# A change to a kernel

A Trainium2 kernel in raw Bass. Each change is traced through the code before it is run; then its result is given, and at the end why.

## The inputs

From the reference program:

~~~python
D_MODEL = 1024
BATCH = 1
SEQ = 256
DEPTH = 2
CTX_LEN = 256
GRID_W = 64
N_HEADS = 8
HEAD_DIM = 64
ATT_W = N_HEADS * HEAD_DIM
WIN_ROWS = 8
WIN_COLS = 16
HY_W = 512
HY_ORDER = 2
HY_SHORT = 3
HY_EMB = 33
HY_BANDS = (HY_EMB - 1) // 2
HY_FILT = 64
HY_DECAY_TARGET = 1e-2
HY_FAST_PCT = 0.3
HY_SLOW_PCT = 1.5
HY_MAX_DECAY = math.log(HY_DECAY_TARGET) / HY_FAST_PCT
HY_MIN_DECAY = math.log(HY_DECAY_TARGET) / HY_SLOW_PCT
HY_DECAY_SHIFT = 0.05
PROJ_W = 3 * ATT_W + 3 * HY_W + 2 * D_MODEL
D_FF = 2816
N_EXPERTS = 8
TOP_K = 2
N_DENSE = (DEPTH + 1) // 2
N_MOE = DEPTH // 2
N_MOD = 6
EPS = 1e-6
kernel_name = "hybrid_na_hyena_moe_dit_block"
_drawn_inputs = setup_inputs
def setup_inputs(seed: int = 0) -> dict:
    key = jax.random.key(seed)
    ks = jax.random.split(key, 32)
    f32 = jnp.float32
    def nrm(k, shape, s):
        return s * jax.random.normal(k, shape, f32)
    D = D_MODEL
    return {
        'x': nrm(ks[0], (BATCH, SEQ, D), 1.0),
        'c': nrm(ks[1], (BATCH, D), 1.0),
        'ctx': nrm(ks[2], (BATCH, CTX_LEN, D), 1.0),
        'c_ctx': nrm(ks[3], (D,), 1.0),
        'w_mod': nrm(ks[4], (DEPTH, D, N_MOD * D), 0.5 * D ** -0.5),
        'b_mod': nrm(ks[5], (DEPTH, N_MOD * D), 0.02),
        'norm1_g': 1.0 + nrm(ks[6], (DEPTH, D), 0.02),
        'norm2_g': 1.0 + nrm(ks[7], (DEPTH, D), 0.02),
        'w_in': nrm(ks[8], (DEPTH, D, PROJ_W), D ** -0.5),
        'rpb': nrm(ks[9], (DEPTH, N_HEADS, 2 * WIN_ROWS - 1, 2 * WIN_COLS - 1), 0.1),
        'hy_conv_w': nrm(ks[10], (DEPTH, HY_SHORT, 3 * HY_W), HY_SHORT ** -0.5),
        'hy_conv_b': nrm(ks[11], (DEPTH, 3 * HY_W), 0.02),
        'hy_w1': nrm(ks[12], (DEPTH, HY_EMB, HY_FILT), HY_EMB ** -0.5),
        'hy_b1': nrm(ks[13], (DEPTH, HY_FILT), 0.1),
        'hy_w2': nrm(ks[14], (DEPTH, HY_FILT, HY_FILT), HY_FILT ** -0.5),
        'hy_b2': nrm(ks[15], (DEPTH, HY_FILT), 0.1),
        'hy_w3': nrm(ks[16], (DEPTH, HY_FILT, HY_ORDER * HY_W), 0.05 * HY_FILT ** -0.5),
        'hy_freq': 1.0 + nrm(ks[17], (DEPTH, 2, HY_FILT), 0.02),
        'hy_bias': nrm(ks[18], (DEPTH, HY_ORDER, HY_W), 0.5),
        'w_pa': nrm(ks[19], (DEPTH, ATT_W, D), ATT_W ** -0.5),
        'w_pb': nrm(ks[20], (DEPTH, HY_W, D), HY_W ** -0.5),
        'w_o': nrm(ks[21], (DEPTH, D, D), D ** -0.5),
        'ffn_w1': nrm(ks[22], (N_DENSE, D, D_FF), D ** -0.5),
        'ffn_w3': nrm(ks[23], (N_DENSE, D, D_FF), D ** -0.5),
        'ffn_w2': nrm(ks[24], (N_DENSE, D_FF, D), D_FF ** -0.5),
        'moe_router': nrm(ks[25], (N_MOE, D, N_EXPERTS), D ** -0.5),
        'moe_w1': nrm(ks[26], (N_MOE, N_EXPERTS, D, D_FF), D ** -0.5),
        'moe_w3': nrm(ks[27], (N_MOE, N_EXPERTS, D, D_FF), D ** -0.5),
        'moe_w2': nrm(ks[28], (N_MOE, N_EXPERTS, D_FF, D), D_FF ** -0.5),
        'final_g': 1.0 + nrm(ks[29], (D,), 0.02),
    }
def setup_inputs(seed=0):
    import zlib
    import numpy as np
    out = dict(_drawn_inputs(seed))
    spreads = {}
    factors = {'norm1_g': 6.966,
     'norm2_g': 15.917,
     'rpb': 48.185,
     'hy_conv_b': 8.0,
     'hy_b1': 3.435,
     'hy_b2': 2.899,
     'hy_freq': 8.0,
     'final_g': 8.87}
    for name, (base, spread) in spreads.items():
        noise = np.random.default_rng([zlib.crc32(name.encode()), seed]).standard_normal(out[name].shape)
        drawn = base * np.exp(spread * noise) if base else spread * noise
        out[name] = __import__('jax').numpy.asarray(drawn.astype(out[name].dtype))
    for name, factor in factors.items():
        out[name] = (out[name] * factor).astype(out[name].dtype)
    return out
~~~

## The kernel

This version passes the check below. Parts that the changes do not touch are left out, as marked.

~~~python
import math
from contextlib import ExitStack
import numpy as np
import concourse.bass as bass
from concourse import mybir
F32 = mybir.dt.float32
R32 = mybir.dt.float32r
U32 = mybir.dt.uint32
ALU = mybir.AluOpType
ACT = mybir.ActivationFunctionType
AX = mybir.AxisListType.X
P = 128
D = 1024
DK = D // P
L = 256
TOK = 2 * L
# ... lines 17 to 25 left out
BLK = 256
# ... lines 27 to 37 left out
SMALL = (("cc", 2 * DK), ("ident", P), ("b_mod", 96), ("norm1_g", 2 * DK), ("norm2_g", 2 * DK),
# ... lines 39 to 42 left out
MOD_U, U_U, QKV_U, MERGE_U, WO_U, UP_U, DOWN_U = 24, 6, 6, 16, 4, 22, 16
MRING = 4
# ... lines 45 to 50 stand in the diff
CAP, GRP = 96, 32
ROUNDS = 3
FF_W = (256, 256, 192)
UNIT_KB = 8
SLOTS_KB = (48, 56, 64, 72, 80, 88, 96, 108, 116, 163, 171, 0, 8, 16)
# ... lines 56 to 80 left out
def build(nc, t, out):
    base, n_units = unit_bases()
    top = ExitStack()
    with top:
        def sem(name):
            return top.enter_context(nc.semaphore(name))
        def sb(stack, name, shape, dt=F32):
            return stack.enter_context(nc.sbuf_tensor(name, shape, dt))
        X = sb(top, "x_residual", [P, DK, TOK])
# ... lines 90 to 95 left out
        ident = part_of("ident")
# ... lines 97 to 104 left out
        ones = sb(top, "ones", [P, P])
        eps = sb(top, "eps", [P, 1])
        unused = sb(top, "unused", [P, 1])
        svec = sb(top, "svec", [P, DK, P // MRING])
# ... lines 109 to 113 left out
        sq = sb(top, "squares", [P, 2, TOK])
        act1 = sb(top, "filter_act", [P, L])
        PS = top.enter_context(nc.psum_tensor("psum", [P, 8, 512], F32))
# ... lines 117 to 121 left out
        mring = sb(m1, "mod_units", [P, MRING, 2048])
# ... lines 123 to 141 left out
        def mod_rows(l, i):
            return mrow if l or 2 <= i < LATE_TRIP else mrow0[:]
# ... lines 144 to 187 left out
        ering = [at(f"expert_units{n}", kb, [P, 2048]) for n, kb in enumerate(SLOTS_KB)]
# ... lines 189 to 223 left out
        evac = sem("evac")
        dve_chain = sem("dve_chain")
# ... lines 226 to 231 stand in the diff
        setup_done = sem("setup_done")
        f_pe, f_po, f_ac, f_dv = (sem("f_" + s) for s in ("pe", "po", "ac", "dv"))
        n_sq, n_pe, n_rt = sem("n_sq"), sem("n_pe"), sem("n_rt")
# ... lines 235 to 257 left out
        z_d, z_yh, z_yl, z_c = (sem("z_" + s) for s in ("down", "yh", "yl", "copy"))
        e_y0, e_y3, e_yh, e_yl = (sem("e_" + s) for s in ("y0", "y3", "yh", "yl"))
# ... lines 260 to 265 stand in the diff
                return mslots_late[n][:]
            if n < MRING - 1:
                return mslots[n][:]
            return mslot1[:] if i == 1 else mslot2[:]
# ... lines 270 to 280 left out
        pooled = [0, 6, 6, 6, 0, 0]
        adds_before = [sum(c - 1 for c in pooled[:q] if c) for q in range(6)]
# ... lines 283 to 292 left out
            return sum(GATHER_STEPS) * g + sum(GATHER_STEPS[:i])
        def gather_out(i, j):
# ... lines 295 to 300 stand in the diff
            return PS[:, bank + r // 2, r % 2 * BLK:r % 2 * BLK + w]
        block = top.enter_context(nc.Block())
        @block.sync
        def _(sp):
            def load(u, s, dst, src):
                sp.dma_start(dst, src).then_inc(raw_in[s], 16)
            def free(u):
                if not isinstance(u, int) or u >= 2:
                    sp.wait_ge(lo_done, u - 1)
# ... lines 310 to 313 left out
            def mod_load(i, n):
                into = m0_in if i else m_in
                sp.dma_start(mslot(0, i, n), unit(t["w_mod"][0], MRING * i + n)).then_inc(into[n], 16)
            for l in range(2):
                b = base[l]
                if l == 0:
                    sp.dma_start(mlp[:], t["mlp"]).then_inc(mlp_in, 16)
                    sp.dma_start(X[:, 0:4, :], t["x_all"][:, 0:4, :]).then_inc(x_in[0], 16)
                    sp.dma_start(X[:, 4:DK, :], t["x_all"][:, 4:DK, :]).then_inc(x_in[1], 16)
                    sp.dma_start(fw3s[0], t["hy_w3"]).then_inc(tap_in[0], 16)
                    sp.dma_start(decays[0][:], t["decay"]).then_inc(tap_in[0], 16)
                    sp.dma_start(dftks[0][:], t["dftk"]).then_inc(tap_in[0], 16)
                    for i in range(2):
                        for n in range(MRING):
# ... lines 328 to 330 left out
                    for u in range(2, U_U):
                        for n in range(MRING if u < LATE_TRIP else 0):
                            sp.wait_ge(md_pe, MRING * (u - 1) + n + 1)
                            if u == 2 and n == MRING - 1:
                                sp.wait_ge(f_dv, 4)
# ... lines 336 to 338 left out
                else:
                    with sp.Fori(0, U_U // 2) as i:
                        for s in range(2):
                            free(b["u"] + 2 * i + s)
                            sp.wait_ge(n_pe, 8 * 2 + pooled[2])
                            load(0, s, raw[:, s, :], unit(t["w_in"][l], 2 * i + (OFF_U // BLK + s)))
                with sp.Fori(0, QKV_U // 2) as i:
# ... lines 346 to 354 left out
                for n in range(WO_U):
                    if n == 2 and l == 0:
                        sp.wait_ge(unit_done, b["wo"])
                        sp.wait_ge(m_sum, 4)
                        for m in range(MRING):
                            mod_load(LATE_TRIP, m)
                    free(b["wo"] + n)
                    load(0, n % 2, raw[:, n % 2, :], unit(t["w_o"][l], n))
                if l == 0:
                    with sp.Fori(0, NB) as i:
# ... lines 365 to 370 left out
                            load(0, s, raw[:, s, 0:11 * P], unit(t["ffn_w2"], 2 * i + s))
                    with sp.Fori(0, DK) as i:
# ... lines 373 to 384 stand in the diff
                        if kind == "down":
                            into, src = ering[n % RING][:], t["moe_w2"][e, 4 * r + u]
                        elif r < 2:
                            into, src = ering[n % RING][:], t["moe_" + kind][e, 4 * r + u]
                        else:
                            into, src = ering[n % RING][:, 0:8 * FF_W[2]], t["moe_" + kind + "_rest"][e, u]
                        sp.dma_start(into, src).then_inc(e_in[n % RING], 16)
            experts(0)
            sp.wait_ge(flag_ready, 1)
            with sp.If(sp.value_load(overi[0:1, 0:1], min_val=0, max_val=1) == 1):
                experts(1)
                experts(2)
            for i in range(4):
                sp.wait_ge(o_ready, 2 * i + 2)
                sp.dma_start(out[2 * i * P:(2 * i + 2) * P].rearrange("(k p) t -> p k t", p=P),
                             X[:, 2 * i:2 * i + 2, L:TOK]).then_inc(out_done, 16)
            sp.wait_ge(out_done, 64)
        @block.gpsimd
        def _(pool):
# ... lines 404 to 409 left out
            def square_add(q, k):
                c0 = norm_c0[q]
                pool.wait_ge(n_sq, 8 * q + k + 1)
                if k == 1 and q > 1:
                    pool.wait_ge(n_pe, 8 * q)
                if k > 1:
                    pool.wait_ge(n_add, adds_before[q] + k - 1)
                one = sq[:, 0, c0:TOK] if k == 1 else square_sum(q)
                nc.gpsimd.tensor_tensor(square_sum(q), one, sq[:, k % 2, c0:TOK], ALU.add).then_inc(n_add, 1)
            def mod1_loads(i):
                for n in range(MRING):
                    pool.wait_ge(md_pe, MOD_U + MRING * i + n - MRING + 1)
                    load(mring[:, n, :], t["w_mod"][1][MRING * i + n], m1_in[n])
            for l in range(2):
                if l == 1:
                    load(decays[1][:], t["decay"], tap_in[1])
# ... lines 426 to 438 stand in the diff
                pool.wait_ge(y_lo, (2 if l == 0 else 3))
                load(mask[:], t["mask"], bias_in)
                load(bias[:], t["rpb"][l], bias_in)
                for k in range(1, pooled[2 * l + 1]):
                    square_add(2 * l + 1, k)
# ... lines 444 to 447 left out
        def _(act):
            A = nc.scalar.activation
            def hi(u, s, half, n=2048):
# ... lines 451 to 453 left out
                A(WH[:, s, 0:n], raw[:, s, 0:n], ACT.Copy).then_inc(hi_done, 1)
            def gate_hi(u, i, j):
# ... lines 456 to 461 left out
                A(to, of, ACT.Copy).then_inc(hi_done if j else half_hi, 1)
            def ahead_loop(b, i, stride, n):
                u0 = b + n + 2
# ... lines 465 to 470 stand in the diff
                    act.wait_ge(n_pe, 8 * q + k - 1)
                slot = k % 2
                A(sq[:, slot, c0:TOK], X[:, k, c0:TOK], ACT.Square).then_inc(n_sq, 1)
            def root_table():
                A(unused[:], eps[:, 0:1], ACT.Sqrt)
            def norm_root(q):
                c0 = norm_c0[q]
                act.wait_ge(n_pe, 8 * q + 8)
                A(rs[:, c0:TOK], PS[:, 0 if q >= 4 else 7, c0:TOK], ACT.Sqrt, bias=eps[:, 0:1], scale=1.0 / D).then_inc(n_rt, 1)
            def norm_hi(q, shift, hh, first=0, count=2 * DK):
# ... lines 481 to 483 left out
                for j in range(first, min(first + count, len(todo))):
# ... lines 485 to 488 left out
                    A(dst, sq[:, it % 2, 0:L], ACT.Identity,
                      bias=mod[:, mb + k, s:s + 1]).then_inc(n_hi, 1)
            def spectrum_out(l, q):
                act.wait_ge(f_pe, 11 * l + 4 + q)
                A(spec[:, q // 5, q % 5, :], PS[:, spectrum_bank(l, q), :], ACT.Copy).then_inc(f_ac, 1)
            def filter_arg(j):
                act.wait_ge(f_pe, j + 1)
                A(arg[:, j, :], PS[:, 6, 0:L], ACT.Identity, bias=mlp[:, FB_AT + 2 * j:FB_AT + 2 * j + 1]).then_inc(f_ac, 1)
            def filter_sine(j):
                act.wait_ge(f_po, j + 1)
                A((act0, act1)[j][:], arg[:, j, :], ACT.Sin).then_inc(f_ac, 1)
            conv_items = 0
            att_n = att_q = 0
            for l in range(2):
                b = base[l]
                c0 = 0 if l == 0 else L
                if l == 0:
# ... lines 506 to 516 left out
                    A(svec[:, :, 0:2], cvec, ACT.Silu).then_inc(s_ready, 1)
# ... lines 518 to 556 left out
                for o in range(2):
                    for s in range(l, 2):
# ... lines 559 to 567 left out
                        if o == 1:
                            act.wait_ge(y_z, n + 1)
                            A(OHH[:, :, s * L:(s + 1) * L], zt[:, :, :], ACT.Copy).then_inc(y_hi, 1)
# ... lines 571 to 576 left out
                A(V[:, 2:4, :], PS[:, 2:4, :], ACT.Copy).then_inc(evac, 1)
# ... lines 578 to 581 left out
                def probs_out(m):
# ... lines 583 to 586 left out
                    A(PTS[n // 2 % 2][:, n % 2, 0:width], PS[:, 6, 0:width], ACT.Copy).then_inc(a_pt, 1)
# ... lines 588 to 591 left out
                for m in range(len(steps) + 4):
# ... lines 593 to 596 left out
                    if r == sig_at and i < 4:
                        act.wait_ge(unit_done, b["merge"] + 2 * i + 1)
                        act.wait_ge(g_part, 4 * l + i)
                        A(sq[:, :, c0:TOK], PS[:, 0:2, c0:TOK], ACT.Tanh, scale=0.5).then_inc(g_sig, 1)
# ... lines 601 to 614 left out
                for i in range(4):
# ... lines 616 to 625 left out
                    A(sg[:, :, c0:TOK], PS[:, bank:bank + 2, c0:TOK], ACT.Tanh, scale=0.5).then_inc(m_sig, 1)
                    merge_hi(8 + 2 * i + 3)
                    act.wait_ge(m_sum, 4 * l + i + 1)
                    A(MH[:, 2 * i:2 * i + 2, c0:TOK], sg[:, :, c0:TOK], ACT.Identity, scale=0.5).then_inc(m_hi, 1)
# ... lines 630 to 638 left out
                if l == 0:
                    norm_hi(1, SHIFT2, HH)
                    act.nop().then_inc(up_silu, 1)
                    with act.Fori(0, NB) as i:
# ... lines 643 to 645 left out
                        A(sq[:, :, :], PS[:, 0:2, :], ACT.Silu).then_inc(up_silu, 1)
                        ahead_loop(b["up"], i, 2, 1)
                        act.wait_ge(up_mid, i + 2)
                        A(MDH[:, bass.ds(2 * i, 2), :], sq[:, :, :], ACT.Copy).then_inc(up_hi, 1)
# ... lines 650 to 660 left out
            def tokens_hi(hf):
                for c in range(2):
                    act.wait_ge(h_tr, 2 * hf + c + 1)
                    A(HTH[:, c, hf * 512:(hf + 1) * 512], PS[:, HTB[2 * hf + c], :], ACT.Copy).then_inc(h_ev, 1)
# ... lines 665 to 667 left out
            A(gt[:, :, 1:2], gt[:, :, 0:1], ACT.Exp).then_inc(r_ev, 1)
            def experts(g):
                def gathered(i):
                    for j in range(0, GATHER_STEPS[i], 2):
                        act.wait_ge(g_pe, gather_steps_before(g, i) + j + 1)
                        A(*gather_out(i, j), ACT.Copy).then_inc(g_act, 1)
                def silu(e, r):
# ... lines 675 to 678 left out
                    A(sil[:, :, 0:FF_W[r]], up_out(0, FF_W[r]), ACT.Silu).then_inc(e_silu, 1)
                def turned(e, r):
# ... lines 681 to 688 left out
                    A(midT[:, 3, :].rearrange("p (r j) -> p r j", r=ROUNDS), of[:, :, CAP:P], ACT.Copy).then_inc(e_t0, 1)
                def product_out(e):
# ... lines 691 to 695 left out
                    A(YO[0:CAP, 0:3 * BLK].rearrange("p (r f) -> p r f", r=3), up_out(4, BLK)[0:CAP], ACT.Copy).then_inc(e_y0, 1)
                def weighted(e):
# ... lines 698 to 702 left out
                    A(YH[0:CAP, :], YO[0:CAP, :], ACT.Identity, scale=wslot[0:CAP, e:e + 1]).then_inc(e_yh, 1)
                def last_weighted():
# ... lines 705 to 708 left out
                    A(YH[0:CAP, 0:2 * BLK], PS[0:CAP, 4, :], ACT.Identity, scale=w).then_inc(z_yh, 1)
                    act.wait_ge(e_use, done_at(g, e, "down", 2))
                    A(YH[0:CAP, 2 * BLK:3 * BLK], PS[0:CAP, 5, 0:BLK], ACT.Identity, scale=w).then_inc(z_yh, 1)
                    act.wait_ge(z_c, g + 1)
                    A(YH[0:CAP, 3 * BLK:D], YO[0:CAP, 3 * BLK:D], ACT.Identity, scale=w).then_inc(z_yh, 1)
                def scatter_turned():
                    for q in range(4):
                        act.wait_ge(p_tr, 4 * g + q + 1)
                        A(selT[0:CAP, 2 * q:2 * q + 2, :], PS[0:CAP, 6 + q % 2, :].rearrange("p (e t) -> p e t", e=2), ACT.Copy).then_inc(p_selT, 1)
                    act.wait_ge(p_wpe, g + 1)
                    A(wslot[0:CAP, :], PS[0:CAP, 7, 0:NE], ACT.Copy).then_inc(p_w, 1)
# ... lines 720 to 734 left out
                turned(NE - 1, 2)
# ... lines 736 to 750 left out
        def _(dve):
            V_ = nc.vector
            TT, TS, STT = V_.tensor_tensor, V_.tensor_scalar, V_.scalar_tensor_tensor
# ... lines 754 to 767 left out
            def gate_lo(u, i, j):
# ... lines 769 to 772 left out
                low, of, high = (w.rearrange("p (k j f) -> p k j f", j=2, f=P)[:, :, j, :]
                                 for w in (WL[:, 0, :], raw[:, 0, :], WH[:, 0, :].bitcast(F32)))
# ... lines 775 to 785 stand in the diff
            def mod_both(l, i):
                mod_row(l, i)
                mod_out(l, i)
            def norm_reciprocal(q):
                c0 = norm_c0[q]
                dve.wait_ge(n_rt, q + 1)
                link(V_.reciprocal(rs[:, c0:TOK], rs[:, c0:TOK]))
            def norm_lo(q, shift, scale, hh, hl):
# ... lines 794 to 797 left out
                def low(j):
# ... lines 799 to 802 left out
                    STT(hl[:, k, dst], sq[:, it % 2, 0:L], mod[:, mb + k, s:s + 1],
                        hh[:, k, dst].bitcast(F32), ALU.add, ALU.subtract).then_inc(n_lo, 1)
                for j, (k, s) in enumerate(todo):
# ... lines 806 to 808 left out
                    STT(sq[:, it % 2, 0:L], X[:, k, s * L:(s + 1) * L], scale[:, k, s:s + 1],
# ... lines 810 to 814 left out
            V_.memset(ones[:], 1.0).then_inc(setup_done, 1)
            V_.memset(svec[:], 0.0).then_inc(setup_done, 1)
            V_.memset(eps[:], EPS).then_inc(setup_done, 1)
# ... lines 818 to 821 left out
            for l in range(2):
# ... lines 823 to 836 left out
                if l == 0:
# ... lines 838 to 845 left out
                    dve.wait_ge(md_out, 2)
# ... lines 847 to 873 left out
                if l == 0:
                    dve.wait_ge(md_out, LATE_TRIP)
# ... lines 876 to 922 left out
                def v_out(half):
                    dve.wait_ge(unit_done, b["qkv"] + QKV_U)
                    dve.wait_ge(y_lo, conv_c)
                    V_.tensor_copy(V[:, 2 * half:2 * half + 2, :], PS[:, 2 * half:2 * half + 2, :]).then_inc(evac, 1)
# ... lines 927 to 941 left out
                for m in range(len(steps) + 4):
# ... lines 943 to 974 left out
                    if r == 0 and 1 <= i <= 4:
                        dve.wait_ge(g_sig, 4 * l + i)
                        dve.wait_ge(unit_done, b["merge"] + 2 * i)
                        STT(part[:, 2 * i - 2:2 * i, c0:TOK], sq[:, :, c0:TOK], 1.0, PS[:, 2:4, c0:TOK], ALU.add, ALU.mult).then_inc(g_part, 1)
# ... lines 979 to 1000 left out
                for n in range(WO_U):
                    dve.wait_ge(unit_done, b["wo"] + n + 1)
                    for j in range(2):
                        for s in range(l, 2):
                            m = 2 * n + j
                            cols = slice(s * L, (s + 1) * L)
                            last = STT(X[:, m, cols], PS[:, 2 * (n % 2) + j, cols], mod[:, MCH * l + GATE1 * DK + m, s:s + 1],
                                       X[:, m, cols], ALU.mult, ALU.add)
# ... lines 1009 to 1012 left out
                if l == 0:
# ... lines 1014 to 1016 left out
                    mod_both(0, LATE_TRIP)
                    with dve.Fori(0, NB) as i:
# ... lines 1019 to 1022 left out
                        TT(sq[:, :, :], sq[:, :, :], PS[:, 2:4, :], ALU.mult).then_inc(up_mid, 1)
                        dve.wait_ge(up_hi, i + 1)
                        TT(MDL[:, bass.ds(2 * i, 2), :], sq[:, :, :], MDH[:, bass.ds(2 * i, 2), :].bitcast(F32),
# ... lines 1026 to 1035 stand in the diff
                        dve.wait_ge(unit_done, b["down"] + 2 * m + 2)
                        for s in range(2):
                            cols = slice(s * L, (s + 1) * L)
                            last = STT(X[:, m, cols], PS[:, m % 2, cols], mod[:, GATE2 * DK + m, s:s + 1],
# ... lines 1040 to 1048 stand in the diff
                    TT(HTL[:, c, hf * 512:(hf + 1) * 512], PS[:, HTB[2 * hf + c], :],
                       HTH[:, c, hf * 512:(hf + 1) * 512].bitcast(F32), ALU.subtract).then_inc(h_lo, 1)
# ... lines 1051 to 1054 left out
            link(V_.tensor_copy(logits[:], PS[:, 4:6, 0:NE]))
            for c in range(2):
                last = V_.max(tv[:, c, :], logits[:, c, :])
            link(last)
            for c in range(2):
                last = V_.max_index(ti[:, c, :], tv[:, c, :], logits[:, c, :])
            link(last)
            link(V_.tensor_copy(tif[:], ti[:]))
# ... lines 1063 to 1065 left out
            TT(msk[:], oh[:, :, 0, :], oh[:, :, 1, :], ALU.add).then_inc(r_mask, 1)
            TT(gt[:, :, 0:1], tv[:, :, 1:2], tv[:, :, 0:1], ALU.subtract).then_inc(r_top, 1)
# ... lines 1068 to 1073 stand in the diff
                dve.wait_ge(r_ev, 1)
                link(TS(gt[:, :, 2:3], gt[:, :, 1:2], 1.0, None, ALU.add))
                link(V_.reciprocal(gt[:, :, 2:3], gt[:, :, 2:3]))
# ... lines 1077 to 1079 left out
            def overflow():
                dve.wait_ge(r_cnt, 1)
                link(V_.tensor_reduce(over[:, 0:1], PS[:, 4, 0:NE], AX, ALU.max))
                TS(overi[:, 0:1], over[:, 0:1], CAP + 0.5, None, ALU.is_gt).then_inc(flag_ready, 1)
                dve.wait_ge(flag_ready, 1)
            def experts(g):
                def gathered(i):
                    for j in range(1, GATHER_STEPS[i], 2):
                        dve.wait_ge(g_pe, gather_steps_before(g, i) + j + 1)
                        V_.tensor_copy(*gather_out(i, j)).then_inc(g_dve, 1)
# ... lines 1090 to 1097 left out
                def turned(e, r):
# ... lines 1099 to 1102 left out
                    elif e:
                        dve.wait_ge(e_use, done_at(g, e - 1, "down", 2))
                    if r == 2:
                        V_.tensor_copy(midT[:, 4:6, :], PS[:, 7, 0:2 * CAP].rearrange("p (t j) -> p t j", t=2)).then_inc(e_t1, 1)
                    else:
                        of = PS[:, 7, 0:ROUNDS * P].rearrange("p (r j) -> p r j", r=ROUNDS)
                        V_.tensor_copy(midT[:, 4:7, :], of[:, :, 0:CAP])
                        V_.tensor_copy(midT[:, 7, :].rearrange("p (r j) -> p r j", r=ROUNDS), of[:, :, CAP:P]).then_inc(e_t1, 1)
                def weighted(e):
# ... lines 1112 to 1114 left out
                    elif g:
                        dve.wait_ge(z_yl, 4 * g)
                    for r in range(ROUNDS):
                        last = V_.tensor_copy(YO[GRP * r:GRP * (r + 1), 3 * BLK:D], part_out(4, r, BLK)[CAP:P, :])
# ... lines 1119 to 1121 left out
                def scattered(e, rs_):
                    for r in rs_:
                        dve.wait_ge(sc_pe, 4 * (NE * g + e) + r + 1)
                        for j in range(2):
                            f = 2 * r + j
                            ins = STT(X[:, f, L:TOK], PS[:, scatter_bank(e, r), j * L:(j + 1) * L], mod[:, MCH + GATE2 * DK + f, 1:2],
                                      X[:, f, L:TOK], ALU.mult, ALU.add)
                        ins.then_inc(sc_ev, 1)
                def last_weighted():
# ... lines 1131 to 1134 left out
                    def fourth(r):
                        return V_.tensor_copy(YO[GRP * r:GRP * (r + 1), 3 * BLK:D], part_out(4, r, BLK)[CAP:P, :])
# ... lines 1137 to 1153 left out
                for i in range(NE // 2):
# ... lines 1155 to 1157 left out
                    if i == 0:
                        if g == 0:
                            tokens_lo(1)
                        gathered(0)
                        if g == 0:
                            gate_weights()
                            overflow()
                for e in range(NE):
                    if e:
                        turned(e - 1, 2)
# ... lines 1168 to 1170 left out
                    turned(e, 0)
# ... lines 1172 to 1175 left out
                    turned(e, 1)
# ... lines 1177 to 1179 left out
                turned(NE - 1, 2)
# ... lines 1181 to 1187 left out
            link(V_.reciprocal(rs[:, L:TOK], rs[:, L:TOK]))
            for k in range(DK):
                STT(X[:, k, L:TOK], X[:, k, L:TOK], gf[:, k:k + 1], rs[:, L:TOK], ALU.mult, ALU.mult).then_inc(o_ready, 1)
        @block.tensor
        def _(pe):
            MM, TR = nc.tensor.matmul, nc.tensor.transpose
            def mm3(o, wh, wl, xh, xl, first, last):
                MM(o, wh, xh, start=first, stop=False)
                MM(o, wh, xl, start=False, stop=False)
                return MM(o, wl, xh, start=False, stop=last)
# ... lines 1198 to 1209 left out
            def norm_sums(q, ks=range(DK)):
                c0 = norm_c0[q]
                for k in ks:
                    if k < pooled[q] - 1:
                        continue
                    if k == pooled[q] - 1:
                        pe.wait_ge(n_add, adds_before[q] + pooled[q] - 1)
# ... lines 1217 to 1236 stand in the diff
            def mod_turn(l, i):
                pe.wait_ge(md_row, MTRIPS * l + i + 1)
# ... lines 1239 to 1245 stand in the diff
                for k in range(DK):
                    pe.wait_ge(n_lo, items_before[q] + per * (k + 1))
# ... lines 1248 to 1251 left out
            def hyena_inputs(l):
                for n in range(U_U):
# ... lines 1254 to 1260 left out
                    if l == 0 and 1 <= n < LATE_TRIP - 1:
                        mod_turn(0, 1 + n)
                    if l == 0 and n < LATE_TRIP - 2:
                        mod_units(0, 2 + n)
            def filter_taps(l):
                pe.wait_ge(tap_in[l], 16 * 3)
                r = slice(64 * l, 64 * l + 64)
                for o in range(2):
                    for pc in range(2):
                        last = MM(PS[:, 2 * l + 2 * o + pc, :], act1[r, pc * P:(pc + 1) * P], fw3s[l][r, o, :],
                                  start=True, stop=True)
                last.then_inc(f_pe, 1)
            def filter_spectra(l, first=0, end=10):
                for q in range(first, end):
# ... lines 1275 to 1289 left out
                    for c in range(2):
                        if g == 3:
                            for h in range(2):
                                last = MM(PS[h * HALF:(h + 1) * HALF, bank, :], dftks[l][:, c, 6 * HALF:7 * HALF], tapss[l][:, o, c, :],
                                          start=c == 0, stop=c == 1)
                        else:
                            f = 7 * HALF if g == 4 else g * BINS
                            last = MM(PS[:, bank, :], dftks[l][:, c, f:f + BINS], tapss[l][:, o, c, :],
# ... lines 1298 to 1301 left out
            for l in range(2):
                last = MM(PS[64 * l:64 * l + 64, 6, 0:L], mlp[0:33, FW1_AT + 64 * l:FW1_AT + 64 * l + 64], pos, start=True, stop=True)
# ... lines 1304 to 1307 left out
            for l in range(2):
                r = slice(64 * l, 64 * l + 64)
                last = MM(PS[r, 6, 0:L], mlp[r, FW2_AT:FW2_AT + 64], act0[r, :], start=True, stop=True)
# ... lines 1311 to 1317 left out
            mod_units(0, 0)
            filter_spectra(0, 2, 3)
            mod_turn(0, 0)
            filter_spectra(0, 3, 6)
            mod_units(0, 1)
            filter_spectra(0, 6, 7)
            mod_turn(0, 1)
            filter_spectra(0, 7)
            conv_items = 0
            att_n = att_q = 0
# ... lines 1328 to 1340 stand in the diff
                        ready(b["qkv"] + n)
                        pe.wait_ge(evac, evb[l]["qkv"] + n - 1)
# ... lines 1343 to 1348 left out
                for o in range(2):
                    for s in range(l, 2):
# ... lines 1351 to 1356 left out
                        for c in range(2):
                            for ch in range(4):
                                last = TR(PS[:, 4 + c, ch * P:(ch + 1) * P], UV[:, ch, s * L + c * P:s * L + (c + 1) * P], ident)
# ... lines 1360 to 1364 left out
                        for j in range(2):
                            for g in range(2):
                                f = slice((2 * j + g) * BINS, (2 * j + g + 1) * BINS)
                                for c in range(2):
                                    last = MM(PS[0:BINS, 6 - 2 * j + g, :], dftf[:, c, f], VT[:, c, :], start=c == 0, stop=c == 1)
# ... lines 1370 to 1372 left out
                        for ch in range(4):
                            for g in range(3):
                                last = MM(PS[:, 6 + ch // 2, (ch % 2) * L:(ch % 2 + 1) * L], Y[:, g, ch * P:(ch + 1) * P], dfti[:, g, :],
# ... lines 1376 to 1426 left out
                def sums_turn(turned):
                    pe.wait_ge(a_rb, att_q + 1)
                    pe.wait_ge(a_pt, att_n + turned)
# ... lines 1430 to 1532 left out
                if l == 0:
                    mod_units(0, LATE_TRIP)
# ... lines 1535 to 1542 left out
                    mod_turn(0, LATE_TRIP)
# ... lines 1544 to 1549 left out
                    for m in range(DK):
                        pe.wait_ge(evac, evb[l]["down"] + m - 1)
                        for s in range(2):
# ... lines 1553 to 1558 left out
                                last = mm3(PS[:, m % 2, :], WH[:, s, w], WL[:, s, w], MDH[:, k, :], MDL[:, k, :],
                                           k == 0, k == FK - 1)
# ... lines 1561 to 1573 stand in the diff
                for c in range(2):
                    last = MM(PS[:, 4 + c, 0:NE], mo_h[:, k, c * P:(c + 1) * P], router[:, k, :], start=k == 0, stop=k == DK - 1)
                if k == DK - 1:
                    last.then_inc(r_pe, 1)
                for c in range(2):
# ... lines 1579 to 1584 stand in the diff
            MM(PS[:, 4, 0:NE], ones[:], msk[:, 0, :], start=True, stop=False)
            MM(PS[:, 4, 0:NE], ones[:], msk[:, 1, :], start=False, stop=True).then_inc(r_cnt, 1)
            pe.wait_ge(h_ev, 2)
            pe.wait_ge(h_lo, 2)
            def experts(g):
                def gather(i):
                    first, n = GATHERS[i][0], len(GATHERS[i])
                    kp, before = DK // GATHER_STEPS[i], gather_steps_before(g, i)
                    for j in range(GATHER_STEPS[i]):
# ... lines 1594 to 1598 left out
                        elif i:
                            pe.wait_ge((e_t0, e_t1)[j % 2], ROUNDS * (NE * g + first - 1) + 2)
                        for kk in range(kp):
                            k = kp * j + kk
                            for h, src in enumerate((HTH, HTL)):
                                for c in range(2):
                                    ins = MM(PS[:, 6 + j % 2, kk * n * CAP:(kk + 1) * n * CAP], src[:, c, k * P:(k + 1) * P],
# ... lines 1606 to 1609 left out
                def up(e, kind, r):
# ... lines 1611 to 1618 left out
                    for u in range(4):
                        arrived(n + u)
                        W = ering[(n + u) % RING][:, 0:8 * w].rearrange("p (k c f) -> p k c f", k=2, c=4)
# ... lines 1622 to 1673 left out
                def last_down():
                    e, E = NE - 1, NE * g + NE - 1
                    n = unit_at(g, e, "down", 2)
                    for rr in range(ROUNDS):
                        o = part_out(4, rr, BLK)
                        for u in range(3):
# ... lines 1680 to 1684 left out
                            for kk in range(2):
                                k = 2 * u + kk
                                for q in range(4):
                                    s, c = (q, rr) if q < 3 else (rr, 3)
                                    ins = MM(o[GRP * q:GRP * (q + 1), :], midT[:, k, GRP * s:GRP * (s + 1)], W[:, kk, c, :],
# ... lines 1690 to 1694 left out
                def scatter(e, rs_):
# ... lines 1696 to 1698 left out
                    for r in rs_:
# ... lines 1700 to 1703 left out
                        elif e < NE - 1:
                            pe.wait_ge(sc_ev, 4 * E + r - 1)
                        for j in range(2):
                            f = 2 * r + j
                            o = PS[:, scatter_bank(e, r), j * L:(j + 1) * L]
                            MM(o, YH[0:CAP, f * P:(f + 1) * P], selT[0:CAP, e, :], start=True, stop=False)
                            ins = MM(o, YL[0:CAP, f * P:(f + 1) * P], selT[0:CAP, e, :], start=False, stop=True)
                        ins.then_inc(sc_pe, 1)
                def scatter_turn():
                    for q in range(4):
# ... lines 1714 to 1718 left out
                        for j in range(2):
                            for c in range(2):
                                ins = TR(PS[0:CAP, 6 + q % 2, j * L + c * P:j * L + (c + 1) * P], sel[:, c, 2 * q + j, :].bitcast(F32), ident)
                        ins.then_inc(p_tr, 1)
                    pe.wait_ge(p_selT, 4 * g + 4)
                    for e in range(NE):
                        for c in range(2):
                            ins = MM(PS[0:CAP, 7, e:e + 1], sel[:, c, e, :].bitcast(F32), wex[:, c, e:e + 1], start=c == 0, stop=c == 1)
                    ins.then_inc(p_wpe, 1)
# ... lines 1728 to 1733 stand in the diff
                    if e:
                        turn(e - 1, 2)
                    up(e, "up3", 0)
# ... lines 1737 to 1767 left out
        self.eng, self.sem, self.n, self.i, self.per = eng, sem, 0, None, 0
# ... lines 1769 to 1879 left out
~~~

## The check

Each version is built for the chip and then run in the instruction-level simulator with its race detector on. The run must end, and the outputs must be finite and agree with the reference within bounds. A version can fail by a data race, a semaphore race, a deadlock, NaN or inf, wrong values, a read of memory that it has not written, or a refusal by the build. The simulator fills memory that was never written with NaN and refuses most reads of bytes that still belong to an earlier tile. The race detector takes semaphore waits and drains, with what follows from them, as order. Queue order serves between TensorE's matmuls and transposes, except in the row-tile case below; on another engine it does not order a compute instruction's write after an earlier compute instruction's read, whatever the distance. It also counts as data races, when nothing orders them, two engines on one PSUM bank and 32-partition quadrant, reads included; two matmuls from different row tiles of one tiling mode into one bank and quadrant; and two Pool instructions in which different Q7 cores both read or both write the same 16 partitions, the cores being counted from each operand's start partition. A wait on an engine's compute instruction covers its earlier compute instructions. Most reads of SBUF or PSUM bytes last written under another tensor's name are refused, padding included.

## Change 1, to the kernel above

~~~diff
--- before.py
+++ after.py
@@ -45,6 +45,7 @@
 MCH = 48
 MTRIPS = MOD_U // MRING
 MODB, MTB = 4, 5
+LATE_MOD_SLOT = 7
 LATE_TRIP = MTRIPS - 1
 QK_AT = [{0: (0,), 1: (1,), 2: (2,), 3: (3,)}, {0: (0, 1), 1: (2, 3)}]
 SHIFT1, SCALE1, GATE1, SHIFT2, SCALE2, GATE2 = range(6)
@@ -226,6 +227,7 @@
         s_ready = sem("s_ready")
         m_in = [sem(f"m_in{n_}") for n_ in range(MRING)]
         m1_in = [sem(f"m1_in{n_}") for n_ in range(MRING)]
+        m2_in = [sem(f"m2_in{n_}") for n_ in range(MRING)]
         m0_in = [sem(f"m0_in{n_}") for n_ in range(MRING)]
         md_pe = sem("md_pe")
         md_row, md_tr, md_out = sem("md_row"), sem("md_turn"), sem("md_out")
@@ -260,6 +262,8 @@
         g_pe, g_act, g_dve, sc_pe, sc_ev = (sem("g_" + s) for s in ("pe", "act", "dve", "scpe", "scev"))
         p_wpe, p_w = sem("p_weight_pe"), sem("p_weight")
         def mslot(l, i, n):
+            if (l, i) == (1, MTRIPS - 1):
+                return ering[LATE_MOD_SLOT + n][:]
             if l or i == 0:
                 return mring[:, n, :]
             if i == LATE_TRIP:
@@ -295,6 +299,12 @@
             n, kp = len(GATHERS[i]), DK // GATHER_STEPS[i]
             return G[:, kp * j:kp * (j + 1), 0:n, :], \
                 PS[:, 6 + j % 2, 0:kp * n * CAP].rearrange("p (k e s) -> p k e s", k=kp, e=n)
+        def last_square(k):
+            return sq[:, k % 2, k // 2 % 2 * L:(k // 2 % 2 + 1) * L]
+        def mod_rows_out(l, i):
+            return PS[:, 6 if (l, i) == (1, MTRIPS - 1) else MODB, 0:BLK]
+        def mod_turn_out(l, i):
+            return PS[:, 6, BLK:2 * BLK] if (l, i) == (1, MTRIPS - 1) else PS[:, MTB, 0:BLK]
         def up_out(bank, w):
             return PS[:, bank:bank + 2, :].rearrange("p b (r f) -> p (b r) f", f=BLK)[:, 0:ROUNDS, 0:w]
         def part_out(bank, r, w):
@@ -373,12 +383,16 @@
                         down_loads(i)
             sp.wait_ge(unit_done, base[1]["wo"])
             sp.wait_ge(m_lo, 8)
+            for n in range(MRING):
+                sp.dma_start(mslot(1, MTRIPS - 1, n), t["w_mod"][1][MOD_U - MRING + n]).then_inc(m2_in[n], 16)
             def experts(g):
                 for e, kind, r in SEQ:
                     for u in range(units_of(kind, r)):
                         n = unit_at(g, e, kind, r) + u
                         if n >= RING:
                             sp.wait_ge(e_use, n - RING + 1)
+                        elif n == LATE_MOD_SLOT:
+                            sp.wait_ge(md_pe, 2 * MOD_U)
                         elif n == EARLY_SLOTS:
                             sp.wait_ge(lo_done, n_units)
                             sp.wait_ge(unit_done, n_units)
@@ -426,13 +440,14 @@
                     load(dftks[1][:], t["dftk"], tap_in[1])
                     pool.wait_ge(unit_done, base[0]["down"])
                     mod1_loads(0)
-                    for k in range(1, MTRIPS):
+                    for k in range(1, MTRIPS - 1):
                         mod1_loads(k)
                         if k > 1:
                             square_add(2, k - 1)
-                    pool.wait_ge(md_pe, 2 * MOD_U)
+                    pool.wait_ge(md_pe, 2 * MOD_U - MRING)
                     load(fw3s[1], t["hy_w3"], tap_in[1])
-                    square_add(2, MTRIPS - 1)
+                    for k in range(MTRIPS - 2, pooled[2]):
+                        square_add(2, k)
                 pool.wait_ge(unit_done, base[l]["u"] + 1 - l)
                 dft_loads()
                 pool.wait_ge(y_z, (4 if l == 0 else 6))
@@ -465,6 +480,11 @@
                 hi(u0 + stride * i, n % 2, u0 // 2 + (stride // 2) * i)
             def norm_square(q, k):
                 c0 = norm_c0[q]
+                if q >= 4:
+                    if k >= 4:
+                        act.wait_ge(n_pe, 8 * q + k - 3)
+                    A(last_square(k), X[:, k, L:TOK], ACT.Square).then_inc(n_sq, 1)
+                    return
                 if 2 <= k < pooled[q] + 2:
                     act.wait_ge(n_add, adds_before[q] + max(1, k - 2))
                 elif 8 * q + k >= 2:
@@ -775,11 +795,11 @@
                 TT(low, of, high, ALU.subtract).then_inc(lo_done if j else half_lo, 1)
             def mod_row(l, i):
                 dve.wait_ge(md_pe, MOD_U * l + MRING * i + MRING)
-                V_.tensor_copy(mod_rows(l, i), PS[:, MODB, 0:BLK]).then_inc(md_row, 1)
+                V_.tensor_copy(mod_rows(l, i), mod_rows_out(l, i)).then_inc(md_row, 1)
             def mod_out(l, i):
                 dve.wait_ge(md_tr, MTRIPS * l + i + 1)
                 m = bass.ds(MCH * l + 2 * MRING * i, 2 * MRING)
-                turned = PS[:, MTB, 0:BLK].rearrange("p (j n x) -> p n j x", j=2, n=MRING)[:, :, :, 0:2]
+                turned = mod_turn_out(l, i).rearrange("p (j n x) -> p n j x", j=2, n=MRING)[:, :, :, 0:2]
                 TT(mod[:, m, :].rearrange("p (n j) s -> p n j s", j=2), turned,
                    bmod[:, m].rearrange("p (n j) -> p n j", j=2).unsqueeze(3).to_broadcast([P, MRING, 2, 2]),
                    ALU.add).then_inc(md_out, 1)
@@ -1026,10 +1046,10 @@
                            ALU.subtract).then_inc(up_lo, 1)
                     dve.wait_ge(md_out, MTRIPS)
                     for m in range(DK):
-                        if 1 <= m <= MTRIPS:
+                        if 1 <= m < MTRIPS:
                             mod_row(1, m - 1)
                         lo(b["down"] + 2 * m + 2, 0, 11 * P if m < DK - 1 else 2048)
-                        if 1 <= m <= MTRIPS:
+                        if 1 <= m < MTRIPS:
                             mod_out(1, m - 1)
                         if m == DK - 1:
                             decayed(1)
@@ -1040,9 +1060,10 @@
                                        X[:, m, cols], ALU.mult, ALU.add)
                         last.then_inc(evac, 1)
                         lo(b["down"] + 2 * m + 3, 1, 11 * P if m < DK - 1 else 2048)
-                    dve.wait_ge(md_out, 2 * MTRIPS)
+                    dve.wait_ge(md_out, 2 * MTRIPS - 1)
                 else:
                     norm_lo(3, SHIFT2, na2, None, None)
+                    mod_row(1, MTRIPS - 1)
             def tokens_lo(hf):
                 for c in range(2):
                     dve.wait_ge(h_ev, 2 * hf + c + 1)
@@ -1068,6 +1089,7 @@
             dve.wait_ge(r_mask, 1)
             link(TS(rank[:], msk[:], -1000.0, 1000.0, ALU.mult, ALU.add))
             tokens_lo(0)
+            mod_out(1, MTRIPS - 1)
             dve.wait_ge(r_rank, 1)
             link(TT(rank[:], rank[:], PS[:, 5, 0:2 * NE].rearrange("p (c e) -> p c e", c=2), ALU.add))
             def gate_weights():
@@ -1217,20 +1239,22 @@
                         MM(PS[:, 7, c0:TOK], ones[:], square_sum(q), start=True, stop=False).then_inc(n_pe, pooled[q])
                         continue
                     pe.wait_ge(n_sq, 8 * q + k + 1)
-                    MM(PS[:, 0 if q >= 4 else 7, c0:TOK], ones[:], sq[:, k % 2, c0:TOK], start=k == 0, stop=k == DK - 1).then_inc(n_pe, 1)
+                    MM(PS[:, 0 if q >= 4 else 7, c0:TOK], ones[:], last_square(k) if q >= 4 else sq[:, k % 2, c0:TOK], start=k == 0, stop=k == DK - 1).then_inc(n_pe, 1)
             def mod_units(l, i):
                 if l or i:
                     pe.wait_ge(md_row, MTRIPS * l + i)
                 rows = P // MRING
                 for k in range(DK):
                     for n in range(MRING):
-                        if k == 0 and l:
+                        if k == 0 and (l, i) == (1, MTRIPS - 1):
+                            pe.wait_ge(m2_in[n], 16)
+                        elif k == 0 and l:
                             pe.wait_ge(m1_in[n], 16 * (i + 1))
                         elif k == 0 and i:
                             pe.wait_ge(m0_in[n], 16 * i)
                         elif k == 0:
                             pe.wait_ge(m_in[n], 16)
-                        last = MM(PS[n * rows:(n + 1) * rows, MODB, 0:BLK], svec[:, k, :],
+                        last = MM(mod_rows_out(l, i)[n * rows:(n + 1) * rows], svec[:, k, :],
                                   mslot(l, i, n)[:, k * BLK:(k + 1) * BLK], start=k == 0, stop=k == DK - 1)
                         if k == DK - 1:
                             last.then_inc(md_pe, 1)
@@ -1239,7 +1263,7 @@
                 if l or i:
                     pe.wait_ge(md_out, MTRIPS * l + i)
                 for j in range(2):
-                    last = TR(PS[:, MTB, j * P:(j + 1) * P], mod_rows(l, i)[:, j * P:(j + 1) * P], ident)
+                    last = TR(mod_turn_out(l, i)[:, j * P:(j + 1) * P], mod_rows(l, i)[:, j * P:(j + 1) * P], ident)
                 last.then_inc(md_tr, 1)
             def streamed(q, c0):
                 per = (items_before[q + 1] - items_before[q]) // DK
@@ -1328,13 +1352,13 @@
             for l in range(2):
                 b = base[l]
                 c0 = 0 if l == 0 else L
-                pe.wait_ge(md_out, MTRIPS * 2 if l else 2)
+                pe.wait_ge(md_out, MTRIPS * 2 - 1 if l else 2)
                 if l:
                     filter_spectra(l)
                 pe.wait_ge(f_ac, 10 * l + 14)
                 hyena_inputs(l)
                 pe.wait_ge(dft_in, 16 * 2 * (l + 1))
-                pe.wait_ge(md_out, MTRIPS * 2 if l else LATE_TRIP)
+                pe.wait_ge(md_out, MTRIPS * 2 - 1 if l else LATE_TRIP)
                 def qk_half(n, j):
                     first = c0 if n < 2 else 0
                     if j == 0:
@@ -1561,13 +1585,14 @@
                             last.then_inc(unit_done, 1)
                             if s == 0 and m:
                                 norm_sums(2, [m - 1])
-                            if s == 0 and 1 <= m <= MTRIPS:
+                            if s == 0 and 1 <= m < MTRIPS:
                                 mod_turn(1, m - 1)
-                        if m < MTRIPS:
+                        if m < MTRIPS - 1:
                             mod_units(1, m)
                         if m == DK - 2:
-                            pe.wait_ge(md_out, 2 * MTRIPS)
+                            pe.wait_ge(md_out, 2 * MTRIPS - 1)
                             filter_taps(1)
+            mod_units(1, MTRIPS - 1)
             pe.wait_ge(n_rt, 4)
             for k in range(DK):
                 pe.wait_ge(n_hi, items_before[3] + k + 1)
@@ -1579,6 +1604,7 @@
                     turned = TR(PS[:, HTB[2 * (k // 4) + c], k % 4 * P:(k % 4 + 1) * P], mo_h[:, k, c * P:(c + 1) * P], ident)
                     if k % 4 == 3:
                         turned.then_inc(h_tr, 1)
+            mod_turn(1, MTRIPS - 1)
             pe.wait_ge(r_mask, 1)
             MM(PS[:, 5, 0:2 * NE], tri[:], msk[:].rearrange("p c e -> p (c e)"), start=True, stop=True)
             MM(PS[:, 5, NE:2 * NE], ones[:], msk[:, 0, :], start=False, stop=True, skip_group_check=True).then_inc(r_rank, 1)
@@ -1728,6 +1754,8 @@
                 if g:
                     pe.wait_ge(sc_ev, 4 * NE * g)
                 pe.wait_ge(p_sel, NE // 2 * g + 1)
+                if g == 0:
+                    pe.wait_ge(md_out, 2 * MTRIPS)
                 gather(0)
                 for e in range(NE):
                     up(e, "up1", 0)
~~~

### Trace

1. Diff, in order.
- `LATE_MOD_SLOT = 7`: a constant.
- `m2_in`: four new semaphores.
- `mslot(1, 5, n)` becomes `ering[7 + n]`, at 108, 116, 163 and 171 KB.
- Helpers: `last_square` puts four 256-wide places in `sq`; mod rows go to PSUM bank 6 columns 0:256 and mod turns to bank 6 columns 256:512, for trip (1,5) only.
- SP: four loads before `experts(0)`, and a wait `md_pe` 48 at n == 7.
- Pool: trips 1..4, `md_pe` 44, adds split differently.
- ACT: `norm_square` for q >= 4 gets its own branch.
- DVE: mod trips 0..4 in the down loop, `md_out` 11, late `mod_row` and `mod_out`.
- PE: `last_square`, `m2_in`, new outputs, `md_out` 11, late `mod_units`/`mod_turn`, and `md_out` 12 before `gather(0)`.

2. Which modulation is delayed? A trip writes `mod` columns `MCH * l + 8 * i` onward, eight of them. Trip (1,5) writes 88..95, which is `MCH + GATE2 * DK`. The printed reader is `scattered`. Shift2 and scale2 of layer 1 are trips 3 and 4, still finished early. The delay therefore takes nothing from norms 2 and 3.

3. `md_pe`: layer 0 gives 24; (1,0)..(1,4) give 44; (1,5) gives 48. `mod_units(1, 5)` waits `md_row` 11, which is 6 + 5. `mod_row(1, 5)` waits 24 + 20 + 4 = 48. `mod_turn` waits `md_row` 12 and `md_out` 11; `mod_out` waits `md_tr` 12. All counts are reachable. PE's wait 11 at the head of layer 1 and in the m == 6 part matches five trips plus six.

4. Down loop by hand. At m = 0 PE runs `mod_units(1,0)`; at m = 1 DVE copies it, PE turns it and computes trip 1. At m = 4 PE computes trip 4 (`m < 5`), and at m = 5 `mod_turn(1,4)` and DVE `mod_out(1,4)` finish. At m = 6 `md_out` 11 is met before `filter_taps(1)` writes banks 4 and 5. No trip is doubled or lost.

5. Pool: k = 1 loads only; k = 2, 3, 4 add squares 1, 2, 3. Then `md_pe` 44 proves trip 4 has left `mring`, `fw3s[1]` is loaded, and `range(4, 6)` adds 4 and 5. That is five adds, as `pooled[2] - 1` demands. Could adding late stop ACT? Square 5 needs `n_add` relative 3, already posted in the loop. PE asks for the fifth add at m = 6, while `md_pe` 44 arrives at the end of m = 4. No cycle.

6. Are the expert slots free when SP loads them? The loads stand after `unit_done` and `m_lo` 8, exactly the point from which the early expert units went. `EARLY_SLOTS` is in left-out lines; the address list runs 48..171 for eleven slots and then 0, 8, 16, which fits a boundary at 11. Slots 7..10 are then early ones, and the `elif n == 7` does not hide the other branch. The declared dtype of `ering` rests in a left-out helper; no dtype argument is passed at its call, like `mring`.

7. Reuse of those slots: expert unit 7 waits `md_pe` 48. PE waits each `m2_in[n]` at 16 first, so DMA, matmul and next DMA are chained. Units 8..10 come later on SP behind the same wait. Bytes are written and read under the `ering` names. Each `m2_in` takes one DMA, so no partial count of another transfer can meet it.

8. Deadlock at SP? `md_pe` 48 needs only `m2_in` and `md_row` 11. All `w_o` loads are issued earlier on SP, so PE can reach `mod_units(1, 5)`. DVE reaches `mod_row` after `norm_lo(3)`, whose root and sums are independent of it. PE then streams, transposes and turns; DVE sends `r_mask` and does `tokens_lo(0)` before `mod_out`. PE's `mod_turn` stands ahead of PE's `r_mask` wait and needs only the earlier `mod_row`. This closes.

9. Bank 6 before: attention's `probs_out` reads `PS[:, 6, ...]`, and merge may use high banks. The w_o products depend on merge's `m_hi`/`m_lo` results, and these follow the bank reads; the printed w_o outputs are banks 0..3. Norm 3 sums lie in bank 7. The four mod outputs are at 32-partition quadrants with full-K operands, hence column tiles, not different row tiles; each quadrant's start flag clears only its own bits, as the Trainium skill's PSUM page measures.

10. Bank 6 between rows and turn: the transposes go to `HTB` banks, whose values are left out. Printed waits `h_ev` 2 and `h_lo` 2 before the gather, with up products then starting at bank 0, suit banks 0..3 but do not prove it. Router sums use 4 and 5. The turn waits `md_row` 12, so DVE's read of bank 6 has ended. `gather(0)` writes bank 6 only after `md_out` 12, so DVE's read of the turned half has ended too.

11. `mrow`: (1,5) copies to it after layer 1's attention, though its earlier uses ended in layer 0's down loop. Its placement is left out. It is written by DVE and then read by PE under one name, so stale names are not the issue; an overlap with a live tensor cannot be shown from printed lines. `svec` is in the top stack, still zero-padded and filled.

12. Is `mod`'s late write ordered with its DVE read? A queue alone would not make it visible: the Trainium skill's VectorE page says the drain does not protect a same-engine read after write. Here PE waits `md_out` 12, later raises `sc_pe`, and `scattered` waits for `sc_pe`. The chain orders it.

13. Final squares. k = 0..3 use (0,low), (1,low), (0,high), (1,high); k = 4 returns to (0,low) and waits `n_pe` 8q + 1, the product of k = 0. k = 7 waits 8q + 4, the product of k = 3. Correct. For q = 4, k < 4 no longer waits; earlier, `norm_root(3)` made ACT wait `n_pe` 32, covering PE and the pooled sum. DVE's writes of `sq` in `norm_lo(3)` precede the scatter work that produces X. PE reads the same expression, of 256 columns.

14. Forecast: no printed line breaks. The riskiest access is trip (1,5) in bank 6, closed toward the gather by `pe.wait_ge(md_out, 2 * MTRIPS)`; the expert slots are closed by SP's `md_pe` 48. The remaining doubt is in the hidden `HTB`, `mrow` and `EARLY_SLOTS`. A pass is expected.

Verdict before the run: it passes the check (chance of passing: 77 in 100).

### Result

The version passed the check. It also gave the right result on a Trainium2 chip.

## Why change 1 passed

A near version deadlocked:

~~~text
DeadlockException: Deadlock detected!
simulate(): machine quiescent with 54 timeline(s) still parked — deadlock:
  core 0 I-11493: parked on SemWait { wait: SyncWait { sync_type: semaphore, id: 135, ant_name: Some("md_out"), wait_mode: sem_ge_imm, wait_value: Some(12), wait_reg: None }, receive_overhead_ns: 29 }
  core 0 I-3107: 
~~~

From that version to this one:

~~~diff
--- before.py
+++ after.py
@@ -1090,4 +1090,5 @@
             link(TS(rank[:], msk[:], -1000.0, 1000.0, ALU.mult, ALU.add))
             tokens_lo(0)
+            mod_out(1, MTRIPS - 1)
             dve.wait_ge(r_rank, 1)
             link(TT(rank[:], rank[:], PS[:, 5, 0:2 * NE].rearrange("p (c e) -> p c e", c=2), ALU.add))
@@ -1182,5 +1183,4 @@
                         gathered(0)
                         if g == 0:
-                            mod_out(1, MTRIPS - 1)
                             gate_weights()
                             overflow()
~~~

The easiest place to break was the new pair of PE's `pe.wait_ge(md_out, 2 * MTRIPS)` before `gather(0)` and DVE's `mod_out(1, MTRIPS - 1)`. With `MTRIPS` 6 the wait is for 12.

The passing version puts `mod_out` after `tokens_lo(0)`, ahead of `dve.wait_ge(r_rank, 1)` and of `experts(0)`. It needs only `md_tr` 12, from `mod_turn(1, MTRIPS - 1)`, which PE issues before its `r_mask` wait. The twelfth increment therefore depends on nothing from the gather. It also ends DVE's read of bank 6 before `gather(0)` writes that bank.

The near version put `mod_out` after `gathered(0)`. There, DVE waits for `g_pe`, raised by PE's gather. PE waits for `md_out` 12 before that gather, and DVE can give the increment only after `gathered(0)`. This is a cycle. The message names a wait on `md_out` with value 12 and reports 54 parked timelines. It cuts off before the second wait's semaphore, so `g_pe` as DVE's parked wait is likely, read from the code.

The deciding rule comes from the code: an engine's increment placed behind its own wait cannot satisfy the other engine's wait that precedes the answer.

The trace in hindsight. Steps 3, 8 and 10 carry the result: `md_tr` 12 and `md_out` 12 are reachable, and bank 6 is released before the gather. Step 8 put `mod_out` after `tokens_lo(0)`, and that order is enough, though no step set it against `gathered(0)` by name. Step 4 is incomplete in "`filter_taps(1)` writes banks 4 and 5": `2 * l + 2 * o + pc` gives banks 2 to 5. Its `md_out` 11 wait still ends the use of 4 and 5 by the earlier trips. Steps 6, 10 and 11 rested on left-out lines for `EARLY_SLOTS`, `HTB` and `mrow`; the pass settles that no checked fault arose there.

To carry over. When a late step shares a PSUM bank with the next phase and that phase waits for its evacuation, check that the evacuating instruction stands before every wait of its own engine on that phase's output.
